# A change to a kernel

A Trainium2 kernel in Tile. Each change is traced through the code before it is run; then its result is given, and at the end why.

## The inputs

From the reference program:

~~~python
D_MODEL = 1024
BATCH = 1
SEQ = 1024
DEPTH = 1
GRID_W = 64
CTX_LEN = 256
D_SSD = D_MODEL
SSD_HEADDIM = 64
SSD_HEADS = D_SSD // SSD_HEADDIM
SSD_GROUPS = 4
SSD_HEADS_PER_GROUP = SSD_HEADS // SSD_GROUPS
SSD_STATE = 128
CONV_W = 5
CHUNK = 128
CONV_DIM = D_SSD + 2 * SSD_GROUPS * SSD_STATE
D_FOURIER = D_MODEL // 2
FOURIER_GROUPS = 4
FOURIER_CH = D_FOURIER // FOURIER_GROUPS
D_MIX = D_SSD + D_FOURIER
D_PROJ = D_SSD + CONV_DIM + 2 * SSD_HEADS + D_FOURIER
N_EXPERT_GROUPS = 4
EXPERTS_PER_GROUP = 8
N_EXPERTS = N_EXPERT_GROUPS * EXPERTS_PER_GROUP
TOP_K_INNER = 2
D_EXPERT = D_MODEL // 2
EXPERT_BLOCK = 128
EPS = 1e-6
kernel_name = 'hybrid_ssd_fourier_hmoe_dit_block'
_drawn_inputs = setup_inputs
def setup_inputs(seed: int = 0) -> dict:
    key = jax.random.key(seed)
    ks = jax.random.split(key, 26)
    f32 = jnp.float32
    def nrm(k, shape, scale):
        return jax.random.normal(k, shape, f32) * scale
    def gain(k, shape):
        return 1.0 + 0.05 * jax.random.normal(k, shape, f32)
    dt0 = jnp.exp(jax.random.uniform(ks[10], (DEPTH, 2, SSD_HEADS), f32,
                                     math.log(1e-3), math.log(1e-1)))
    dt_bias = dt0 + jnp.log(-jnp.expm1(-dt0))
    a_log = jnp.log(jax.random.uniform(ks[11], (DEPTH, 2, SSD_HEADS), f32, 1.0, 16.0))
    return {
        'x': nrm(ks[0], (BATCH, SEQ, D_MODEL), 1.0),
        'c': nrm(ks[1], (BATCH, D_MODEL), 1.0),
        'ctx': nrm(ks[2], (BATCH, CTX_LEN, D_MODEL), 1.0),
        'c_ctx': nrm(ks[3], (D_MODEL,), 1.0),
        'w_mod': nrm(ks[4], (DEPTH, D_MODEL, 6 * D_MODEL), D_MODEL ** -0.5),
        'b_mod': nrm(ks[5], (DEPTH, 6 * D_MODEL), 0.02),
        'norm1': gain(ks[6], (DEPTH, D_MODEL)),
        'w_in': nrm(ks[7], (DEPTH, D_MODEL, D_PROJ), D_MODEL ** -0.5),
        'conv_w': nrm(ks[8], (DEPTH, CONV_W, CONV_DIM), CONV_W ** -0.5),
        'conv_b': nrm(ks[9], (DEPTH, CONV_DIM), 0.02),
        'dt_bias': dt_bias,
        'a_log': a_log,
        'd_skip': gain(ks[12], (DEPTH, SSD_HEADS)),
        'ssd_norm': gain(ks[13], (DEPTH, D_SSD)),
        'w_four': nrm(ks[14], (DEPTH, FOURIER_GROUPS, FOURIER_CH, FOURIER_CH), FOURIER_CH ** -0.5),
        'w_out': nrm(ks[15], (DEPTH, D_MIX, D_MODEL), D_MIX ** -0.5),
        'norm2': gain(ks[16], (DEPTH, D_MODEL)),
        'w_rg': nrm(ks[17], (DEPTH, D_MODEL, N_EXPERT_GROUPS), D_MODEL ** -0.5),
        'b_rg': nrm(ks[18], (DEPTH, N_EXPERT_GROUPS), 0.01),
        'w_re': nrm(ks[19], (DEPTH, N_EXPERT_GROUPS, D_MODEL, EXPERTS_PER_GROUP), D_MODEL ** -0.5),
        'b_re': nrm(ks[20], (DEPTH, N_EXPERT_GROUPS, EXPERTS_PER_GROUP), 0.01),
        'w_eg': nrm(ks[21], (DEPTH, N_EXPERTS, D_MODEL, D_EXPERT), D_MODEL ** -0.5),
        'w_eu': nrm(ks[22], (DEPTH, N_EXPERTS, D_MODEL, D_EXPERT), D_MODEL ** -0.5),
        'w_ed': nrm(ks[23], (DEPTH, N_EXPERTS, D_EXPERT, D_MODEL), D_EXPERT ** -0.5),
        'final_norm': gain(ks[24], (D_MODEL,)),
    }
def setup_inputs(seed=0):
    import zlib
    import numpy as np
    out = dict(_drawn_inputs(seed))
    spreads = {}
    factors = {'d_skip': 5.047, 'b_rg': 3.161, 'b_re': 3.959}
    for name, (base, spread) in spreads.items():
        noise = np.random.default_rng([zlib.crc32(name.encode()), seed]).standard_normal(out[name].shape)
        drawn = base * np.exp(spread * noise) if base else spread * noise
        out[name] = jnp.asarray(drawn.astype(out[name].dtype))
    for name, factor in factors.items():
        out[name] = (out[name] * factor).astype(out[name].dtype)
    return out
~~~

## The kernel

This version passes the check below. Parts that the changes do not touch are left out, as marked.

~~~python
import itertools
from contextlib import ExitStack
import concourse.bass as bass
import concourse.tile as tile
from concourse import mybir
from concourse._compat import with_exitstack
F32 = mybir.dt.float32
F32R = mybir.dt.float32r
I32 = mybir.dt.int32
AF = mybir.ActivationFunctionType
ALU = mybir.AluOpType
AX = mybir.AxisListType
PSUM = bass.MemoryType.PSUM
DRAM = bass.MemoryType.DRAM
P = 128
D = 1024
KT = D // P
L = 1024
LC = 256
NQ = (L + LC) // P
NLAT = L // P
EPS = 1e-6
COL_XS, COL_B, COL_C, COL_DT, COL_F = 1024, 2048, 2560, 3072, 3104
# ... lines 24 to 31 stand in the diff
NRAW = 12
NPRE = (10, 12)
AHEAD = 2
NSPL = 4
# ... lines 36 to 38 left out
def block_kernel(ctx: ExitStack, tc: tile.TileContext, A):
    nc = tc.nc
    V, S, G, T = nc.vector, nc.scalar, nc.gpsimd, nc.tensor
    const = ctx.enter_context(tc.tile_pool(name="const", bufs=1))
    ps = ctx.enter_context(tc.tile_pool(name="ps", bufs=8, space=PSUM))
    dram = ctx.enter_context(tc.tile_pool(name="dram", bufs=1, space=DRAM))
# ... lines 45 to 47 left out
    def row_ap(ap, n, parts=P):
        return bass.AP(tensor=ap.tensor, offset=ap.offset, ap=[[0, parts], [1, n]])
    phase1 = ctx.enter_context(ExitStack())
    wctx = ctx.enter_context(ExitStack())
    stream = wctx.enter_context(tc.tile_pool(name="stream", bufs=2, side="right"))
    begin = ctx.enter_context(ExitStack())
    rows = begin.enter_context(tc.tile_pool(name="rows", bufs=1, side="right"))
    ident0 = rows.tile([P, P], F32, name="ident0")
    nc.scalar.dma_start(ident0, A["k_ident"])
# ... lines 57 to 61 left out
    rows_c = rows.tile([16, P], F32, name="rows_c")
    for i, nm in enumerate(("c", "c_ctx")):
        nc.scalar.dma_start(rows_c[8 * i:8 * i + 8, :],
                            bass.AP(tensor=A[nm].tensor, offset=A[nm].offset, ap=[[P, 8], [1, P]]))
    rows_a = rows.tile([P, P], F32, name="rows_a")
    r = 0
    for nm, n in (("norm1", 8), ("ssd_norm", 8), ("conv_b", 16), ("conv_w", 80), ("b_mod", 16)):
        src = A[nm]
# ... lines 70 to 72 left out
    cols = const.tile([P, 144], F32, name="cols")
# ... lines 74 to 92 left out
    neg_half = const.tile([P, 10], F32, name="neg_half")
    V.memset(neg_half, -0.5)
    ones = const.tile([P, P], F32, name="ones")
    V.memset(ones, 1.0)
    def rsqrt_mean(out, ssq, n, eps, pool):
        t = pool.tile([P, out.shape[1]], F32, name="rs_t", bufs=2)
        V.tensor_scalar(t, ssq, 1.0 / n, eps, op0=ALU.mult, op1=ALU.add)
        G.tensor_tensor(out, t, neg_half[:, : out.shape[1]], op=ALU.pow)
    nc.gpsimd.dma_start(sel4, A["k_sel4"])
    nc.gpsimd.dma_start(tri, A["k_tri"])
    dsk = const.tile([P, 8], F32, name="dsk")
    for j in range(2):
        nc.gpsimd.dma_start(dsk[64 * j:64 * j + 64, :],
                            bass.AP(tensor=A["d_skip"].tensor, offset=A["d_skip"].offset + j, ap=[[0, 64], [2, 8]]))
    x_in = A["x"][0]
    ctx_in = A["ctx"][0]
    w_mod = A["w_mod"][0]
    w_in = A["w_in"][0]
    main = phase1.enter_context(tc.tile_pool(name="main", bufs=1))
    amod = main.tile([P, 2, 8], F32, name="amod")
    bmod = main.tile([P, 2, 8], F32, name="bmod")
    h_hi = main.tile([P, KT, L], F32R, name="h_hi")
    h_lo = main.tile([P, KT, L], F32R, name="h_lo")
    four_d = dram.tile([4, P, L], F32, name="four_d")
    mod_d = dram.tile([4, D], F32, name="mod_d")
    H0_d = dram.tile([P, 4, 2, 256], F32, name="H0_d")
    order = [(c, P) for g in range(4) for c in (COL_XS + g * 256, COL_XS + g * 256 + P, COL_B + g * P)]
    order.append((COL_DT, 32))
# ... lines 121 to 123 left out
    for g in range(4):
        order += [(g * 256 + m * P, P) for m in range(2)]
        if g < 3:
            order += [(c, P) for c in group_cols(g + 1)]
    order += [(COL_F + g * P, P) for g in range(4)]
    ready = []
    nload = [0]
    def load_w():
        if nload[0] == len(order):
            return
        col, n = order[nload[0]]
        nload[0] += 1
        raw = stream.tile([P, KT, P], F32, name="w_raw")
        nc.sync.dma_start(raw[:, :, :n], w_in[:, col:col + n].rearrange("(k p) n -> p k n", p=P))
        hi = stream.tile([P, KT, P], F32R, name="w_hi")
        lo = stream.tile([P, KT, P], F32R, name="w_lo")
        S.activation(hi[:, :, :n], raw[:, :, :n], AF.Copy)
        G.tensor_tensor(lo[:, :, :n], raw[:, :, :n], hi[:, :, :n].bitcast(F32), op=ALU.subtract)
        ready.append((col, hi, lo))
    def next_w(col):
        if not ready:
            load_w()
        c, hi, lo = ready.pop(0)
        assert c == col
# ... lines 148 to 159 left out
    def hb(ap):
        return ap[:, :, None].to_broadcast([P, ap.shape[1], 64])
# ... lines 162 to 188 left out
    MW = 256
    def mod_rows(wp, slices, bufs=2, lag=1):
        def finish(s, acc, bm, n2):
            r, cs = s * MW // D, s * MW % D
            pt = bank((1, MW))
            T.matmul(pt, ones[:, 0:1], acc, start=True, stop=True)
            mr = wp.tile([1, MW], F32, name="mr")
            V.tensor_add(mr, pt, bm)
            if r == 2:
                V.scalar_tensor_tensor(mr, mr, 1.0, n2, op0=ALU.add, op1=ALU.mult)
            stores.append((mod_d[r:r + 1, cs:cs + MW], mr))
        prev, stores = [], []
        for s in slices:
            r, cs = s * MW // D, s * MW % D
# ... lines 203 to 270 left out
        S.activation(dhi, pt, AF.Identity, bias=bmod[:, j, k:k + 1], scale=amod[:, j, k:k + 1])
# ... lines 272 to 279 left out
    def mod_cols(n):
# ... lines 281 to 289 left out
        for i in range(KT):
            c0 = 16 * n + 2 * i
# ... lines 292 to 339 left out
    def latent_h():
        for hf in range(2):
# ... lines 342 to 345 left out
            for k in range(KT):
                if hf == 0 and k == 4:
                    norm_in(6, NQ)
                ts = slice(hf * 512, (hf + 1) * 512)
# ... lines 350 to 378 left out
    def dt_path(dp):
# ... lines 380 to 390 left out
        W = NQ * 32
# ... lines 392 to 400 left out
        S.activation(ex, ex, AF.Exp, scale=-1.0)
# ... lines 402 to 414 left out
        V.scalar_tensor_tensor(acc, acc, 2.0, sr, op0=ALU.add, op1=ALU.mult)
# ... lines 416 to 421 left out
        cs, tot = bank((P, W)), bank((P, W))
# ... lines 423 to 453 left out
    def context_states(cw):
        prev = None
        def finish(g, pss):
            h0 = cw.tile([P, 2, 256], F32, name="h0c")
            for d in range(2):
                V.tensor_mul(hv(h0[:, d, :]), hv(pss[0][:, d * 256:(d + 1) * 256]),
                             hb(dec[:, d, 1 if d == 0 else 0, 4 * g:4 * g + 4]))
                V.tensor_add(h0[:, d, :], h0[:, d, :], pss[1][:, d * 256:(d + 1) * 256])
            nc.sync.dma_start(H0_d[:, g], h0)
# ... lines 463 to 479 left out
    def proj_group(g, st):
# ... lines 481 to 483 left out
        for col, key in zip(group_cols(g), ("x0", "x1", "B", "C")):
# ... lines 485 to 487 left out
            dst = st["xs"][int(key[1])] if key[0] == "x" else st[key]
# ... lines 489 to 587 left out
    def ssd_group(g, st):
# ... lines 589 to 592 left out
        tok = gb.tile([P, NLAT, 384], F32, name="tok")
# ... lines 594 to 665 left out
        def gate(j, m):
# ... lines 667 to 669 left out
            ts = slice(j * 512, (j + 1) * 512)
# ... lines 671 to 676 left out
        last = NLAT - 1
# ... lines 678 to 713 left out
        yield inside(last)
# ... lines 715 to 721 left out
    begin.close()
    cwx.close()
    ga_ctx = ctx.enter_context(ExitStack())
    ga = ga_ctx.enter_context(tc.tile_pool(name="ga", bufs=1, side="right"))
    dtc = ctx.enter_context(ExitStack())
    dp = dtc.enter_context(tc.tile_pool(name="dtp", bufs=1))
    sp = dtc.enter_context(tc.tile_pool(name="csp", bufs=2))
    mdq = dtc.enter_context(tc.tile_pool(name="mdq", bufs=1))
    weave((chain(dt_path(dp), context_rest(), context_states(sp)), 38.0), (proj_group(0, sts[0]), 4 * TILE_W),
          (mod_rows(mdq, range(4, 12), 6, 2), 18.0))
    dtc.close()
    cstage.close()
    gb = ssd_ctx.enter_context(tc.tile_pool(name="gb", bufs=1))
    wk = ssd_ctx.enter_context(tc.tile_pool(name="wk", bufs=2))
    for g in range(4):
        nxt, w = [proj_z(g, sts[g])], 2
        if g < 3:
            nxt.append(proj_group(g + 1, sts[g + 1]))
# ... lines 740 to 744 left out
    ssd_ctx.close()
    phase1.close()
    late = ctx.enter_context(tc.tile_pool(name="late", bufs=1))
    g2row = late.tile([P, D], F32, name="g2row")
    NTAB = NE + NFIX + NX
# ... lines 750 to 755 stand in the diff
    iot = late.tile([P, NE], F32, name="iot")
# ... lines 757 to 763 stand in the diff
    gates = late.tile([P, NLAT, 2], F32, name="gates")
    base = late.tile([P, NLAT + 1, NE], F32, name="base")
    moe_ctx = ctx.enter_context(ExitStack())
    raw_pool = moe_ctx.enter_context(tc.tile_pool(name="raw", bufs=1))
    places_free = list(range(NRAW))
    def new_raw(shape, dt=F32):
        n = places_free.pop(0)
        return n, raw_pool.tile(shape, dt, name="e_raw", tag=f"e_raw{n}")
    phase2 = ctx.enter_context(ExitStack())
# ... lines 773 to 780 stand in the diff
    def load_wo(j, pool, tag, bufs, eng):
        n, k2 = j // 6, j % 6 * 2
        wo_raw[j] = pool.tile([P, 2, 512], F32, name="wo_raw", tag=tag, bufs=bufs)
        eng.dma_start(wo_raw[j], A["w_out"][0, k2 * P:(k2 + 2) * P, n * 512:(n + 1) * 512]
                      .rearrange("(k p) n -> p k n", p=P))
    def split_wo(j):
        w, raw = wo[j], wo_raw[j]
        if j % 6 < 4:
            for i in range(2):
                sn = sn_cols[:, j % 6 * 2 + i:j % 6 * 2 + i + 1]
                S.activation(w[:, 0, i], raw[:, i], AF.Copy, scale=sn)
                V.scalar_tensor_tensor(w[:, 1, i], raw[:, i], sn, w[:, 0, i].bitcast(F32), op0=ALU.mult,
                                       op1=ALU.subtract)
        else:
            S.activation(w[:, 0], raw, AF.Copy)
            V.tensor_tensor(w[:, 1], raw, w[:, 0].bitcast(F32), op=ALU.subtract)
    def tokens(g):
        edge, pab = specs.pop(g)
        ft = fo.tile([P, L], F32, name="ft", bufs=2)
# ... lines 800 to 832 left out
        G.tensor_tensor(mlo, mx, mhi.bitcast(F32), op=ALU.subtract)
# ... lines 834 to 836 left out
    def prep_rs(c):
        pr = bank((P, 1))
        T.matmul(pr, reds.pop(c), ones[:, 0:1], start=True, stop=True)
        rss[c] = opl.tile([P, 1], F32, name="rs")
        rsqrt_mean(rss[c], pr, D, 4 * EPS, opl)
# ... lines 842 to 868 left out
                load_ga(3 + i)
            yield 0.1
    weave((four_back(), 24.0), (prep_first(), 1.3))
# ... lines 872 to 877 stand in the diff
    nc.sync.dma_start(wr[:, :, 0:4], A["w_rg"][0].rearrange("(k p) g -> p k g", p=P))
    for g in range(4):
        nc.sync.dma_start(wr[:, :, 4 + 8 * g:12 + 8 * g], A["w_re"][0, g].rearrange("(k p) e -> p k e", p=P))
    br = op.tile([P, 36], F32, name="br")
    nc.sync.dma_start(br[:, 0:4], row_ap(A["b_rg"], 4))
    nc.sync.dma_start(br[:, 4:36], row_ap(A["b_re"], 32))
    mrows = op.tile([16, P], F32, name="mrows")
    nc.sync.dma_start(mrows, mod_d[1:3, :].rearrange("r (k p) -> (r k) p", p=P))
    def prep_four(c):
        split_mix(four_d, c, 4, ow)
        x1s[c] = ow.tile([P, D], F32, name="x1", bufs=3)
        return nc.sync.dma_start(x1s[c], x_in[c * P:(c + 1) * P, :])
    last_load = prep_four(0)
    for i in range(3, 6):
        load_wo(WO_ORDER[6 + i], ow, ("x1T", "x1T", "x1")[i - 3], (2, 2, 3)[i - 3], nc.sync)
# ... lines 893 to 896 left out
    for j, nm in ((0, "g1row"), (2, "a2row"), (1, "s2row")):
        row[j] = op.tile([P, D], F32, name=nm)
        with tc.issue_after(last_load.ins):
            nc.sync.dma_start(row[j], mod_d[j:j + 1, :].to_broadcast([P, D]))
# ... lines 901 to 903 left out
    def router_weights():
# ... lines 905 to 907 left out
        V.tensor_tensor(wra, wr, mcol[:, 8:16, None].to_broadcast([P, KT, 36]), op=ALU.mult)
        pt = bank((P, 36))
        for k in range(KT):
            T.matmul(pt, mcol[:, k:k + 1].to_broadcast([P, P]), wr[:, k, :], start=(k == 0), stop=(k == KT - 1))
        V.tensor_add(br, br, pt)
# ... lines 913 to 922 stand in the diff
    MT = 0.65
    def product(units):
        for c, n, part in units:
            if (c, 8) in mh:
                parts[c] = mh.pop((c, 8)) + mh.pop((c, 4))
                sq2s[c] = ow.tile([P, 2], F32, name="sq2", bufs=3)
            ks = range(8, 12) if part else range(0, 8)
            pt = acc[n, part] = bank()
            if (c, n, part) == (NLAT - 1, 1, 1):
                t = ow.tile([P, 512], F32, name="mixt")
                V.tensor_scalar_mul(t, acc[n, 0], rss[c])
                mix_in(c, slice(n * 512, (n + 1) * 512), t)
# ... lines 935 to 940 left out
            if part:
                cs = slice(n * 512, (n + 1) * 512)
                t = ow.tile([P, 512], F32, name="mixt")
                if (c, n, part) == (NLAT - 1, 1, 1):
                    for i in range(2):
                        ci = slice(n * 512 + i * 256, n * 512 + (i + 1) * 256)
# ... lines 947 to 949 left out
                else:
                    S.activation(t, acc[n, 0], AF.Copy, scale=rss[c])
                    V.tensor_add(t, t, pt)
                    mix_in(c, cs, t)
                S.activation(t, x1s[c][:, cs], AF.Square, accum_out=sq2s[c][:, n:n + 1])
    def second_norm(c):
        ts = slice(c * P, (c + 1) * P)
        x1, sq2 = x1s[c], sq2s[c]
        nc.sync.dma_start(xb[ts, :], x1)
        V.tensor_add(sq2[:, 0:1], sq2[:, 0:1], sq2[:, 1:2])
        rsqrt_mean(sq2[:, 1:2], sq2[:, 0:1], D, EPS, ow)
    def second_mod(c):
        ts = slice(c * P, (c + 1) * P)
        x1, sq2 = x1s[c], sq2s[c]
# ... lines 964 to 970 left out
    def turn(c, halves=(0, 1)):
        if 0 in halves:
            x1Ts[c] = ow.tile([P, KT, P], F32, name="x1T")
# ... lines 974 to 980 left out
    def router(c, halves=(0, 1)):
# ... lines 982 to 989 left out
        if c % 2 == 0:
            lgs[c // 2] = ow.tile([P, 2, 36], F32, name="lg")
        lg = lgs[c // 2]
        V.scalar_tensor_tensor(lg[:, c % 2], pt, sq2s[c][:, 1:2], br, op0=ALU.mult, op1=ALU.add)
    def rt(n, name):
        return ow.tile([P, 2, n], F32, name=name, bufs=1)
    def bc(ap, n):
        return ap.to_broadcast([P, 2, n])
    def io(n):
        return iot[:, None, 0:n].to_broadcast([P, 2, n])
    def first_max(vals, n, name):
        m = rt(1, name + "_m")
        V.tensor_reduce(m, vals, axis=AX.X, op=ALU.max)
        t = rt(n, name + "_t")
        V.tensor_tensor(t, vals, bc(m, n), op=ALU.is_lt)
        V.scalar_tensor_tensor(t, t, 64.0, io(n), op0=ALU.mult, op1=ALU.add)
# ... lines 1006 to 1011 stand in the diff
        lgg = lg[:, :, 0:4]
        mg, ig = first_max(lgg, 4, "fg")
        eg = rt(4, "eg")
# ... lines 1015 to 1017 left out
        V.tensor_reduce(pg, eg, axis=AX.X, op=ALU.add)
        V.reciprocal(pg, pg)
        og = rt(4, "og")
        V.tensor_tensor(og, io(4), bc(ig, 4), op=ALU.is_equal)
        sl4 = ow.tile([P, 2, 4, 8], F32, name="sl4", bufs=1)
        V.tensor_tensor(sl4, lg[:, :, 4:36].rearrange("p c (g e) -> p c g e", g=4),
                        og[:, :, :, None].to_broadcast([P, 2, 4, 8]), op=ALU.mult)
        sl = rt(8, "sl")
        V.tensor_reduce(sl, sl4.rearrange("p c g e -> p c e g"), axis=AX.X, op=ALU.add)
# ... lines 1027 to 1030 left out
        V.tensor_tensor(o1, io(8), bc(i1, 8), op=ALU.is_equal)
# ... lines 1032 to 1036 left out
        V.tensor_tensor(o2, io(8), bc(i2, 8), op=ALU.is_equal)
        zs = rt(1, "zs")
        V.tensor_reduce(zs, es, axis=AX.X, op=ALU.add)
        V.reciprocal(zs, zs)
        V.tensor_tensor(es, es, bc(zs, 8), op=ALU.mult)
        pj = rt(2, "pj")
        st8 = rt(8, "st8")
        for j, o in enumerate((o1, o2)):
            V.tensor_tensor(st8, es, o, op=ALU.mult)
            V.tensor_reduce(pj[:, :, j:j + 1], st8, axis=AX.X, op=ALU.add)
        ps2 = rt(1, "ps2")
        V.tensor_reduce(ps2, pj, axis=AX.X, op=ALU.add)
        V.reciprocal(ps2, ps2)
        V.tensor_tensor(ps2, ps2, pg, op=ALU.mult)
        V.tensor_tensor(gates[:, c0:c0 + 2, :], pj, bc(ps2, 2), op=ALU.mult)
# ... lines 1052 to 1054 left out
        ohr = oh[:, c0:c0 + 2]
# ... lines 1056 to 1060 left out
    def places(r):
        c0 = 2 * r
        ohr = oh[:, c0:c0 + 2]
        bothf = boths.pop(r).rearrange("p c e -> p (c e)")
# ... lines 1065 to 1067 left out
        for i in range(2):
            V.tensor_add(base[:, c0 + i + 1, :], base[:, c0 + i, :], pp[:, (2 + i) * NE:(3 + i) * NE])
        pos = rt(NE, "pos")
        V.tensor_add(pos, base[:, c0:c0 + 2, :], pp[:, 0:2 * NE].rearrange("p (c e) -> p c e", e=NE))
        pm = ow.tile([P, 2, 2, NE], F32, name="pm", bufs=1)
# ... lines 1073 to 1079 stand in the diff
        ohs = ow.tile([P, 2, 2, P], F32, name="ohs", bufs=1)
        for i in range(2):
            for j in range(2):
                V.tensor_scalar(ohs[:, i, j], iotp, posj[:, c0 + i, j:j + 1], None, op0=ALU.is_equal)
        slotp[r] = ohs, rv
    def tables_of(r):
        ohs, rv = slotp.pop(r)
# ... lines 1087 to 1095 left out
    w_g, w_u, w_d = A["w_eg"][0], A["w_eu"][0], A["w_ed"][0]
    def load_part(e, i):
        w = (w_g, w_u, w_d)[i // 2]
        w = w[e] if isinstance(e, int) else w[bass.ds(e, 1)].rearrange("o k n -> (o k) n")
        place, raw = new_raw([P, 4, 512])
        if i < 4:
            load = nc.sync.dma_start(raw, w.rearrange("(p k) n -> p k n", p=P)[:, i % 2 * 4:i % 2 * 4 + 4, :])
        else:
            load = nc.sync.dma_start(raw.rearrange("p (k j) n -> p k (j n)", j=2),
                                     w[i % 2 * 2 * P:(i % 2 + 1) * 2 * P, :].rearrange("(k p) n -> p k n", p=P))
        loads.append(load.ins)
        if len(loads) > AHEAD:
            tc.add_manual_dep(load.ins, loads[-1 - AHEAD].name,
                              mybir.DependencyInfo(mybir.DependencyClass.Sync, mybir.DependencyReason.DATA),
# ... lines 1110 to 1121 stand in the diff
        b, f, f2 = group
        return [(b, 0), (f, 0), (f, 1), (b, 1), (f2, 0), (f2, 1), (b, 2), (f, 2), (f2, 2)]
    seq = [(st, 2 * u + i) for g in groups for st, u in units_of(g) for i in range(2)]
    weights, regs = {}, {}
    def load_ahead(upto=NE, n=None):
        for j in range(len(weights), n or len(seq)):
            st, i = seq[j]
            if st >= upto or not places_free:
                break
            if st >= K0 and st not in regs:
                col = steps[st][0]
                regs[st] = nc.values_load(perm[0:1, col:col + 1], engines=[mybir.EngineType.SP], min_val=0,
                                          max_val=NE - 1)
            weights[st, i] = load_part(regs.get(st, st), i)
# ... lines 1136 to 1141 stand in the diff
    mid_c = [[(c, n, part) for n in range(2) for part in range(2)] for c in range(1, N1)]
    last_c = [(c, n, part) for n in range(2) for c in (N1, N1 + 1) for part in range(2)]
    def end_tile(c):
        second_norm(c)
        if c < NLAT - 1:
            second_mod(c)
        if c + 2 < NLAT:
# ... lines 1149 to 1151 left out
    def at(t, f, *args):
        tasks.append((t, f, args))
# ... lines 1154 to 1176 left out
    for i, dt in enumerate(itertools.chain(*(product(u) for u in (first_c, *mid_c, last_c)))):
        now += dt
        if i % 4 == 3:
            next(g2gen, None)
        while tasks and tasks[0][0] <= now + 0.01:
            _, f, args = tasks.pop(0)
            f(*args)
    second_norm(NLAT - 1)
# ... lines 1185 to 1188 left out
    nc.sync.dma_start(g2row, mod_d[3:4, :].to_broadcast([P, D]))
    load_ahead(K0, NPRE[0])
    turn(NLAT - 1, [1])
    router(NLAT - 1, [1])
    route(3)
    second_mod(NLAT - 1)
    load_ahead(K0, NPRE[1])
# ... lines 1196 to 1201 stand in the diff
    def tmp(shape, name, dt=F32):
        return mp.tile(shape, dt, name=name, bufs=1)
    def sums(row, name):
        t = tmp([P, 2, NE], name)
        V.tensor_copy(t[:, 0], row)
        for i, d in enumerate((1, 2, 4, 8, 16)):
            a, b = t[:, i % 2], t[:, (i + 1) % 2]
            V.tensor_copy(b[:, 0:d], a[:, 0:d])
            V.tensor_add(b[:, d:], a[:, d:], a[:, 0:NE - d])
        return t[:, 1]
# ... lines 1212 to 1224 stand in the diff
        V.scalar_tensor_tensor(key, base[0:NE, NLAT, :], float(NE), iot[0:NE], op0=ALU.mult, op1=ALU.subtract)
        V.tensor_scalar(key[:, 0:K0], iot[0:NE, 0:K0], -1.0, -float(NE), op0=ALU.mult, op1=ALU.add)
        kc, rc = tmp([NE, 1], "rk_kc"), tmp([NE, 1], "rk_rc")
        V.tensor_mul(t, key, eye)
        V.tensor_reduce(kc, t, axis=AX.X, op=ALU.add)
        V.tensor_scalar(t, key, kc, None, op0=ALU.is_gt)
        V.tensor_reduce(rc, t, axis=AX.X, op=ALU.add)
# ... lines 1232 to 1238 stand in the diff
        tt = tmp([NE, 2 * P], "rk_tt")
        V.tensor_copy(tt, pt)
        pp = bank((P, 3 * NE))
        T.matmul(pp[0:1, 2 * NE:], pc, pm, start=True, stop=True)
        for i in range(2):
            T.matmul(pp[:, i * NE:(i + 1) * NE], tt[:, i * P:(i + 1) * P], pm, start=True, stop=True)
# ... lines 1245 to 1250 stand in the diff
        for v, g in itertools.groupby([2 * P] * NFIX + ROWS[NFIX:]):
            m = len(list(g))
            V.memset(cap[:, r:r + m], float(v))
# ... lines 1254 to 1256 left out
        V.tensor_reduce(cc, cap, axis=AX.X, op=ALU.add)
        return rc, cc
    def more_tables(rc, cc):
        t = tmp
        NO = NFIX + NX
        pr = bank((P, 2 * NE))
        for i, c in enumerate((rc, cc)):
            T.matmul(pr[:, i * NE:(i + 1) * NE], c.to_broadcast([NE, P]), ident[0:NE, 0:NE], start=True, stop=True)
# ... lines 1265 to 1267 left out
        ovi = t([P, NE], "ovi", I32)
        V.tensor_sub(ov, base[:, NLAT, :], rk[:, 1])
        V.tensor_scalar_add(ovi, ov, 127.0)
        V.tensor_scalar(ovi, ovi, 7, None, op0=ALU.arith_shift_right)
        V.tensor_copy(ov, ovi)
        V.tensor_scalar_max(ov, ov, 0.0)
        inc = sums(ov, "rk_c2")
# ... lines 1275 to 1281 stand in the diff
        V.tensor_reduce(oc, cmp, axis=AX.X, op=ALU.add)
        yield
        po = bank((1, NX))
        T.matmul(po, oc, ident[0:NX, 0:NX], start=True, stop=True)
        oef = t([1, NX + 1], "oef")
        V.tensor_copy(oef[:, 0:NX], po)
        V.tensor_copy(oef[:, NX:], inc[0:1, NE - 1:NE])
        V.tensor_copy(noe, oef)
        yield
        N2 = NLAT * 2
# ... lines 1292 to 1294 left out
        for i, row in enumerate((rk[:, 0], rk[:, 1], ob)):
            x = t([P, N2], f"ovx{i}")
            V.tensor_tensor(om, ohn, row[:, None, :].to_broadcast([P, N2, NE]), op=ALU.mult)
            V.tensor_reduce(x[:, :, None], om, axis=AX.X, op=ALU.add)
            xs3.append(x)
            yield
        xr, xc, xo = xs3
        V.tensor_sub(xc, posj.rearrange("p c j -> p (c j)"), xc)
        bi, bf = t([P, N2], "ovbi", I32), t([P, N2], "ovbf")
        V.tensor_copy(bi, xc)
        V.tensor_scalar(bi, bi, 7, None, op0=ALU.arith_shift_right)
        V.tensor_copy(bf, bi)
        slot = t([P, N2], "ovsl")
        V.scalar_tensor_tensor(slot, bf, -128.0, xc, op0=ALU.mult, op1=ALU.add)
        xq, g2 = t([P, N2], "ovxq"), t([P, N2], "ovg2")
        V.scalar_tensor_tensor(xq, xo, NFIX + 1.0, bf, op0=ALU.add, op1=ALU.add)
        V.scalar_tensor_tensor(xq, bf, 0.0, xq, op0=ALU.is_ge, op1=ALU.mult)
        V.tensor_scalar(g2, xr, float(NFIX), None, op0=ALU.is_lt)
        V.scalar_tensor_tensor(g2, bf, -1.0, g2, op0=ALU.is_equal, op1=ALU.mult)
# ... lines 1314 to 1321 stand in the diff
        for m in range(0, N2, 4):
            px = bank((P, 2 * NO))
            for n in range(m, m + 4):
                ohx = mp.tile([P, NO], F32, name="ohx")
                V.tensor_scalar(ohx, iot[:, 0:NO], xq[:, n:n + 1], None, op0=ALU.is_equal)
                ohs = mp.tile([P, P], F32, name="ohs")
                V.tensor_scalar(ohs, iotp, slot[:, n:n + 1], None, op0=ALU.is_equal)
                rv = mp.tile([P, 2, NO], F32, name="rv")
                V.tensor_scalar_mul(rv[:, 0], ohx, tv[:, n:n + 1])
                V.tensor_scalar_mul(rv[:, 1], ohx, gf[:, n:n + 1])
                T.matmul(px, ohs, rv.rearrange("p a b -> p (a b)"), start=(n == m), stop=(n == m + 3))
            if m:
                V.tensor_add(acc, acc, px)
            else:
# ... lines 1336 to 1341 stand in the diff
        lo = mp.tile([P, 2, 512], F32R, name="e_lo", bufs=NSPL)
        w = raw[:, k:k + 2, :]
        S.activation(hi, w, AF.Copy)
        V.tensor_tensor(lo, w, hi.bitcast(F32), op=ALU.subtract)
        return hi, lo
    def kind_of(cols):
        return "three" if len(cols) > 1 else "two" if rows_of(cols[0]) in TWO else "one"
    def turned(src, kind, name, kt):
        n = src.shape[0]
        def new(part, m, dt):
            t = mp.tile([P, kt, P], dt, name=name + part, tag=name, bufs=XBUFS[name])
            return t.rearrange("p k t -> p (k t)")[:, 0:kt * m].rearrange("p (k t) -> p k t", t=m)
        whole = None
        if kind == "one":
            whole = new("w", n, F32)
        elif kind == "two":
# ... lines 1358 to 1361 left out
        for j in range(0, kt, 4):
            pt = bank((P, 4 * n))
            for i in range(4):
                T.transpose(pt[:, i * n:(i + 1) * n], src[:, (j + i) * P:(j + i + 1) * P], ident[:n, :n])
            pt = pt.rearrange("p (k t) -> p k t", t=n)
            if kind == "one":
# ... lines 1368 to 1371 left out
        return (whole,) if kind == "one" else (hi, lo, whole)
    def mm(out, kind, x, k, w, i, first, last):
        if kind == "one":
            T.matmul(out, x[0][:, k, :], w[:, i, :], start=first, stop=last)
            return
        xh, xl, both = x
        if kind == "three":
            T.matmul(out, xh[:, k, :], w[0][:, i, :], start=first, stop=False)
            T.matmul(out, xh[:, k, :], w[1][:, i, :], start=False, stop=False)
            T.matmul(out, xl[:, k, :], w[0][:, i, :], start=False, stop=last)
            return
        low = lambda: T.matmul(out[0:xh.shape[2]], xh[:, k, :], w[1][:, i, :], start=False, stop=False)
        if last:
            low()
        T.matmul(out, both[:, k, :], w[0][:, i, :], start=first, stop=last)
        if not last:
            low()
    def rows_bank(kind, x):
        return bank(((x[2] if kind == "two" else x[0]).shape[2], 512))
# ... lines 1391 to 1397 left out
    def half_up(kind, xs, st, i0, mid):
        pts = [rows_bank(kind, x) for x in xs]
        for k2 in range(0, KT, 2):
            part = i0 + k2 // 4
            raw = weights[st, part][1]
            w = raw[:, k2 % 4:k2 % 4 + 2, :] if kind == "one" else split(raw, k2 % 4)
            for x, pt in zip(xs, pts):
                for i in range(2):
                    mm(pt, kind, x, k2 + i, w, i, k2 + i == 0, k2 + i == KT - 1)
            if k2 % 4:
                done(st, part)
            if k2 == 4:
# ... lines 1410 to 1416 stand in the diff
            w = raw[:, k % 2 * 2:k % 2 * 2 + 2, :] if kind == "one" else split(raw, k % 2 * 2)
            for n in range(2):
                for a, pt in zip(as_, pts[n]):
                    mm(pt, kind, a, k, w, n, k == 0, k == 3)
            if k % 2:
                done(st, 4 + k // 2)
            if k == 1:
                mid()
        for n in range(2):
            ns = slice(n * 512, (n + 1) * 512)
            for col, y, pt in zip(cols, ys, pts[n]):
                m = rows_of(col)
# ... lines 1429 to 1437 stand in the diff
        return t
    def up_prod(t, pu):
        n = t.shape[0]
        a = mp.tile([P, 512], F32, name="e_a", tag="e_t", bufs=5)[:n]
        V.tensor_mul(a, t, folded(pu, a))
        return a
    class Expert:
        def __init__(self, st, cols):
            self.st, self.cols, self.kind = st, cols, kind_of(cols)
        def fetch(self):
            self.rows = [gather(c) for c in self.cols]
        def turn_x(self):
            self.xs = [turned(x, self.kind, "xe", KT) for x in self.rows]
        def turn_a(self):
            self.ats = [turned(a, self.kind, "ae", 4) for a in self.as_]
        def unit(self, u, mid):
            if u == 0:
                pg = half_up(self.kind, self.xs, self.st, 0, mid)
                self.ts = [up_gate(p, rows_of(c)) for p, c in zip(pg, self.cols)]
            elif u == 1:
# ... lines 1458 to 1468 stand in the diff
        regs[e] = nc.values_load(first[:, e:e + 1], engines=[mybir.EngineType.SP], min_val=0, max_val=NE - 1)
    load_ahead(K0)
    tables = more_tables(*rank_experts())
# ... lines 1472 to 1477 stand in the diff
            for _ in tables:
                pass
        for st in then:
            experts[st].fetch()
        units = units_of(group)
# ... lines 1483 to 1501 stand in the diff
            more_expert = Expert(NE + j, [col])
            more_expert.fetch()
            more_expert.turn_x()
            for u in range(3):
# ... lines 1506 to 1528 stand in the diff
    t = {}
    t["k_ident"] = np.eye(P, dtype=np.float32)
    le = (i[:, None] <= i[None, :])
    t["k_tri"] = np.stack([le, le.T], 1).astype(np.float32)
    t["k_sel4"] = np.tile(np.eye(2, dtype=np.float32), (2, 1))
    t["k_mask"] = (np.stack([~le, ~le.T], 1) * np.float32(-1e30)).astype(np.float32)
    n = np.arange(P)
    ang = 2 * np.pi * (n[:, None] * n[None, :] % P) / P
    t["k_dft"] = (np.stack([np.cos(ang), np.sin(ang)], 1) / np.sqrt(L * P)).astype(np.float32)
    n = np.arange(256)
    tab = np.zeros((4, 2, P, 256))
    for q, (f, odd) in enumerate(((np.cos, 0), (np.cos, 1), (np.sin, 0), (np.sin, 1))):
        tab[q] = f((2 * np.pi / L) * (n[:, None] * (2 * n[None, :] + odd) % L)).reshape(2, P, 256)
    t["k_tab"] = np.ascontiguousarray(tab.transpose(2, 0, 1, 3)).astype(np.float32)
    t["k_alt"] = np.where(n % 2 == 0, 1.0, -1.0).astype(np.float32)[None]
# ... lines 1544 to 1552 stand in the diff
        "d_skip", "ssd_norm", "w_four", "w_out", "norm2", "w_rg", "b_rg", "w_re", "b_re", "w_eg", "w_eu", "w_ed",
        "final_norm"]
def kernel(**inputs):
    import numpy as np
    import concourse.bacc as bacc
    from concourse.bass_utils import run_bass_kernel_spmd
    nc = bacc.Bacc("TRN2", target_bir_lowering=False, num_devices=1)
    arrays = {n: np.ascontiguousarray(inputs[n]) for n in _INS}
    arrays.update(_tables())
    A = {}
    feed = {}
    for n, a in arrays.items():
        feed[f"in_{n}"] = a
        A[n] = nc.dram_tensor(f"in_{n}", a.shape, mybir.dt.from_np(a.dtype), kind="ExternalInput").ap()
    A["out"] = nc.dram_tensor("out_0", (1, L, D), F32, kind="ExternalOutput").ap()
    with tile.TileContext(nc) as tc:
        block_kernel(tc, A)
    r = run_bass_kernel_spmd(nc, [feed], core_ids=[0])
    return r.results[0]["out_0"]
~~~

## The check

Each version is built for the chip and then run in the instruction-level simulator with its race detector on. The run must end, and the outputs must be finite and agree with the reference within bounds. A version can fail by a data race, a semaphore race, a deadlock, NaN or inf, wrong values, a read of memory that it has not written, or a refusal by the build. The simulator fills memory that was never written with NaN and refuses most reads of bytes that still belong to an earlier tile. Tile gives a tile its slot at its first write; tiles of one tag take their slots in the order in which the code first writes them, while other ready work may be reordered; a deadlock over slots is found when the kernel is built. The race detector takes semaphore waits and drains, with what follows from them, as order. Queue order serves between TensorE's matmuls and transposes, except in the row-tile case below; on another engine it does not order a compute instruction's write after an earlier compute instruction's read, whatever the distance. It also counts as data races, when nothing orders them, two engines on one PSUM bank and 32-partition quadrant, reads included; two matmuls from different row tiles of one tiling mode into one bank and quadrant; and two Pool instructions in which different Q7 cores both read or both write the same 16 partitions, the cores being counted from each operand's start partition. A wait on an engine's compute instruction covers its earlier compute instructions. Most reads of SBUF or PSUM bytes last written under another tensor's name are refused, padding included.

## Change 1, to the kernel above

~~~diff
--- before.py
+++ after.py
@@ -24,8 +24,9 @@
 NE = 32
 K0 = 2
 NFIX = 3
-BIG = (3, 4, 5, 0, 6, 7, 1, 8, 9, 2, 10, 11)
-FEW = (2, 1, 2, 1, 2, 1, 1, 2, 1, 1, 2, 2)
+BIG = (3, 4, 5, 0, 6, 7, 1, 8, 9, 2, 10)
+FEW = (2, 1, 2, 1, 2, 2, 1, 2, 1, 2, 2)
+LAST = 11
 ROWS = [128] * 8 + [96] * 4 + [64] * 12 + [32] * 6 + [128] * K0
 TWO = (64, 32)
 NX = 20
@@ -750,6 +751,7 @@
     gate_t = late.tile([P, NTAB], F32, name="gate_t")
     tabs = late.tile([P, 2 * NE], F32, name="tabs")
     idx_t = late.tile([P, NTAB], I32, name="idx_t")
+    idx_x = late.tile([P, NTAB], I32, name="idx_x")
     perm = late.tile([1, NE], I32, name="perm")
     first = late.tile([1, K0], I32, name="first")
     noe = late.tile([1, NX + 1], I32, name="noe")
@@ -757,7 +759,7 @@
     nc.scalar.dma_start(iot, A["k_iota"])
     iotp = late.tile([P, P], F32, name="iotp")
     nc.scalar.dma_start(iotp, A["k_iotp"])
-    sid = late.tile([P, 2, NLAT + 1], F32, name="sid")
+    sid = late.tile([P, 2, 2 * NLAT], F32, name="sid")
     nc.scalar.dma_start(sid, A["k_tok"])
     oh = late.tile([P, NLAT, 2, NE], F32, name="oh")
     posj = late.tile([P, NLAT, 2], F32, name="posj")
@@ -773,8 +775,9 @@
     opl = phase2.enter_context(tc.tile_pool(name="opl", bufs=2))
     fo_ctx = ctx.enter_context(ExitStack())
     fo = fo_ctx.enter_context(tc.tile_pool(name="fo", bufs=1, side="right"))
-    xb = dram.tile([L + P, D], F32, name="xb")
-    hb2 = dram.tile([L + P, D], F32, name="hb2")
+    xb = dram.tile([L, D], F32, name="xb")
+    hb2 = dram.tile([L, D], F32, name="hb2")
+    yb = dram.tile([2 * L, D], F32, name="yb")
     wo = [new_raw([P, 2, 2, 512], F32R)[1] for _ in range(NRAW)]
     places_free.extend(range(NRAW))
     wo_raw = {}
@@ -872,6 +875,8 @@
     fo_ctx.close()
     ga_ctx.close()
     wctx.close()
+    xgp = moe_ctx.enter_context(tc.tile_pool(name="xgp", bufs=1, side="right"))
+    xgs = [xgp.tile([P, D], F32, name=f"xg{i}") for i in range(2)]
     op = phase2.enter_context(tc.tile_pool(name="op", bufs=1, side="right"))
     ow = phase2.enter_context(tc.tile_pool(name="ow", bufs=2, side="right"))
     wr = op.tile([P, KT, 36], F32, name="wr")
@@ -913,10 +918,8 @@
     strict = op.tile([P, P], F32, name="strict")
     V.tensor_sub(strict, tri[:, 0, :], ident)
     V.memset(base[:, 0, :], 0.0)
-    zero = ow.tile([P, D], F32, name="zero", tag="x1T")
-    G.memset(zero, 0.0)
-    nc.scalar.dma_start(xb[L:L + P, :], zero)
-    nc.scalar.dma_start(hb2[L:L + P, :], zero)
+    for t in xgs:
+        G.memset(t, 0.0)
     def mix_in(c, cs, t):
         V.tensor_mul(t, t, g1row[:, cs])
         V.tensor_add(x1s[c][:, cs], x1s[c][:, cs], t)
@@ -1006,6 +1009,8 @@
         ix = rt(1, name + "_i")
         V.tensor_reduce(ix, t, axis=AX.X, op=ALU.min)
         return m, ix
+    def token_rows(cs):
+        V.tensor_scalar(idx_x[:, cs], idx_t[:, cs], 4 * L - 1 - L, None, op0=ALU.bitwise_and)
     def route(r):
         c0 = 2 * r
         lg = lgs.pop(r)
@@ -1073,7 +1078,7 @@
         V.tensor_tensor(pm, ohr, pos[:, :, None, :].to_broadcast([P, 2, 2, NE]), op=ALU.mult)
         V.tensor_reduce(posj[:, c0:c0 + 2, :], pm, axis=AX.X, op=ALU.add)
         tv = rt(2, "tv")
-        V.tensor_tensor(tv, sid[:, 0, c0:c0 + 2, None].to_broadcast([P, 2, 2]), posj[:, c0:c0 + 2, :], op=ALU.subtract)
+        V.tensor_tensor(tv, sid[:, 0, 2 * c0:2 * c0 + 4].rearrange("p (c j) -> p c j", j=2), posj[:, c0:c0 + 2, :], op=ALU.subtract)
         rv = ow.tile([P, 2, 2, 2, NE], F32, name="rv", bufs=1)
         V.tensor_tensor(rv[:, :, :, 1], ohr, gates[:, c0:c0 + 2, :, None].to_broadcast([P, 2, 2, NE]), op=ALU.mult)
         V.tensor_tensor(rv[:, :, :, 0], ohr, tv[:, :, :, None].to_broadcast([P, 2, 2, NE]), op=ALU.mult)
@@ -1110,12 +1115,18 @@
                               reason="loads in flight")
         return place, raw
     steps = [[NE - K0 + e] for e in range(K0)]
+    steps_last = NE - 1
     groups = [list(range(K0))]
-    few = iter(range(len(BIG), NE - K0))
+    few = iter(range(LAST + 1, NE - K0))
     for r, m in zip(BIG, FEW):
         groups.append(list(range(len(steps), len(steps) + 1 + m)))
         steps += [[r, NE + r] if r < NFIX else [r]] + [[next(few)] for _ in range(m)]
+    groups.append([len(steps)])
+    steps.append([LAST])
+    assert len(steps) == NE
     def units_of(group):
+        if len(group) == 1:
+            return [(group[0], u) for u in range(3)]
         if len(group) == 2:
             b, f = group
             return [(b, 0), (f, 0), (b, 1), (f, 1), (b, 2), (f, 2)]
@@ -1136,6 +1147,8 @@
     def done(st, i):
         places_free.append(weights[st, i][0])
         load_ahead()
+        if len(weights) == len(seq):
+            load_fins()
     CW = 24 * MT
     N1 = NLAT - 2
     first_c = [(0, n, part) for part in range(2) for n in range(2)]
@@ -1196,6 +1209,7 @@
     places(3)
     tables_of(3)
     V.tensor_scalar(idx_t[:, NE - K0:NE], tabs[:, 0:K0], sid[:, 1, 0:1], None, op0=ALU.add)
+    token_rows(slice(NE - K0, NE))
     V.tensor_copy(gate_t[:, NE - K0:NE], tabs[:, NE:NE + K0])
     phase2.close()
     mp = moe_ctx.enter_context(tc.tile_pool(name="moe", bufs=2))
@@ -1212,13 +1226,15 @@
     def rows_of(col):
         return ROWS[col] if col < NE else P
     last_gather = [None]
-    def gather(col):
-        n = rows_of(col)
-        xg = mp.tile([P, D], F32, name="xg", bufs=3)
-        i = G.indirect_dma_start(out=xg[:n], out_offset=None, in_=hb2,
-                                 in_offset=bass.IndirectOffsetOnAxis(ap=idx_t[:n, col:col + 1], axis=0))
+    taken = itertools.count()
+    def rows_at(src, idx, n, last=L - 1):
+        xg = xgs[next(taken) % len(xgs)]
+        i = G.indirect_dma_start(out=xg[:n], out_offset=None, in_=src, bounds_check=last, oob_is_err=False,
+                                 in_offset=bass.IndirectOffsetOnAxis(ap=idx[:n], axis=0))
         last_gather[0] = i.ins
         return xg[:n]
+    def gather(col):
+        return rows_at(hb2, idx_x[:, col:col + 1], rows_of(col))
     def rank_experts():
         eye = ident[0:NE, 0:NE]
         key, t = tmp([NE, NE], "rk_k"), tmp([NE, NE], "rk_t")
@@ -1232,7 +1248,7 @@
         pm = tmp([NE, NE], "rk_p")
         V.tensor_scalar(pm, iot[0:NE], rc, None, op0=ALU.is_equal)
         pc = tmp([NE, 1], "rk_pc")
-        V.tensor_scalar_add(pc, sid[0:NE, 1, 0:1], -float(L))
+        V.tensor_scalar_add(pc, sid[0:NE, 1, 0:1], -2.0 * L)
         pt = bank((NE, 2 * P))
         for i in range(2):
             T.transpose(pt[:, i * P:(i + 1) * P], tabs[:, i * NE:(i + 1) * NE], ident)
@@ -1245,6 +1261,7 @@
         n = NE - K0
         V.tensor_copy(perm, pp[0:1, 2 * NE:])
         V.tensor_scalar(idx_t[:, 0:n], pp[:, 0:n], sid[:, 1, 0:1], None, op0=ALU.add)
+        token_rows(slice(0, n))
         V.tensor_copy(gate_t[:, 0:n], pp[:, NE:NE + n])
         cap = tmp([NE, NE], "rk_cap")
         r = 0
@@ -1275,7 +1292,7 @@
         ob = t([P, NE], "ob")
         V.tensor_sub(ob, inc, ov)
         cmp, oc, pj = t([NX, NE], "cmp"), t([NX, 1], "oc"), t([NX, 1], "opj")
-        V.tensor_scalar_add(pj, sid[0:NX, 1, 0:1], -float(L))
+        V.tensor_scalar_add(pj, sid[0:NX, 1, 0:1], -2.0 * L)
         V.tensor_scalar(cmp, ob[0:NX], pj, None, op0=ALU.is_le)
         V.scalar_tensor_tensor(cmp, inc[0:NX], pj, cmp, op0=ALU.is_gt, op1=ALU.mult)
         V.tensor_mul(cmp, cmp, iot[0:NX])
@@ -1314,8 +1331,7 @@
         V.scalar_tensor_tensor(g2, xr, 1.0, g2, op0=ALU.add, op1=ALU.mult)
         V.scalar_tensor_tensor(xq, xq, -1.0, g2, op0=ALU.add, op1=ALU.add)
         tv = t([P, N2], "ovtv")
-        V.tensor_tensor(tv.rearrange("p (c j) -> p c j", j=2), sid[:, 0, 0:NLAT, None].to_broadcast([P, NLAT, 2]),
-                        slot.rearrange("p (c j) -> p c j", j=2), op=ALU.subtract)
+        V.tensor_sub(tv, sid[:, 0], slot)
         yield
         gf = gates.rearrange("p c j -> p (c j)")
         acc = t([P, 2 * NO], "ovacc")
@@ -1336,6 +1352,7 @@
                 V.tensor_copy(acc, px)
             yield
         V.tensor_scalar(idx_t[:, NE:], acc[:, 0:NO], sid[:, 1, 0:1], None, op0=ALU.add)
+        token_rows(slice(NE, NTAB))
         V.tensor_copy(gate_t[:, NE:], acc[:, NO:])
     def split(raw, k):
         hi = mp.tile([P, 2, 512], F32R, name="e_hi", bufs=NSPL)
@@ -1410,7 +1427,10 @@
                 mid()
         return pts
     def down(kind, cols, as_, st, mid):
-        ys = [mp.tile([P, D], F32, name="e_y", bufs=2)[:rows_of(col)] for col in cols]
+        if st == steps_last:
+            ys = [mp.tile([P, D], F32, name="e_yl", tag="e_lo", bufs=NSPL)[:rows_of(col)] for col in cols]
+        else:
+            ys = [mp.tile([P, D], F32, name="e_y", bufs=2)[:rows_of(col)] for col in cols]
         pts = [[rows_bank(kind, a) for a in as_] for _ in range(2)]
         for k in range(4):
             raw = weights[st, 4 + k // 2][1]
@@ -1429,9 +1449,12 @@
                 V.scalar_tensor_tensor(y[:, ns], folded(pt, y[:, ns]), gate_t[:m, col:col + 1], g2row[:m, ns],
                                        op0=ALU.mult, op1=ALU.mult)
         return list(zip(cols, ys))
-    def add_rows(col, y):
-        G.indirect_dma_start(out=xb, out_offset=bass.IndirectOffsetOnAxis(ap=idx_t[:rows_of(col), col:col + 1], axis=0),
-                             in_=y, in_offset=None, compute_op=ALU.add)
+    def put_rows(dst, idx, col, y, last):
+        return G.indirect_dma_start(
+            out=dst, out_offset=bass.IndirectOffsetOnAxis(ap=idx[:rows_of(col), col:col + 1], axis=0), in_=y,
+            in_offset=None, bounds_check=last, oob_is_err=False)
+    def keep_rows(col, y):
+        put_rows(yb, idx_t, col, y, 2 * L - 1)
     def up_gate(pg, n):
         t = mp.tile([P, 512], F32, name="e_t", bufs=5)[:n]
         S.activation(t, folded(pg, t), AF.Silu)
@@ -1458,11 +1481,15 @@
                 pu = half_up(self.kind, self.xs, self.st, 2, mid)
                 self.as_ = [up_prod(t, p) for t, p in zip(self.ts, pu)]
             else:
-                for col, y in down(self.kind, self.cols, self.ats, self.st, mid):
-                    add_rows(col, y)
+                self.ys = down(self.kind, self.cols, self.ats, self.st, mid)
+                if self.st != steps_last:
+                    for col, y in self.ys:
+                        keep_rows(col, y)
     experts = [Expert(st, cols) for st, cols in enumerate(steps)]
     for st in groups[0]:
         experts[st].fetch()
+    xgs.append(mp.tile([P, D], F32, name="xg", bufs=1))
+    V.memset(xgs[-1], 0.0)
     for e in range(K0):
         with tc.issue_after(last_gather[0]):
             G.memset(first[:, e:e + 1], e)
@@ -1472,6 +1499,57 @@
     load_ahead()
     for st in groups[0]:
         experts[st].turn_x()
+    out = A["out"][0]
+    fin_x, fin_y, stores = {}, {}, []
+    fn = []
+    def norm_rows(src, n):
+        o = mp.tile([P, D], F32, name="fin_o", tag="e_hi", bufs=NSPL)[:n]
+        sq2 = mp.tile([P, 2], F32, name="fsq")
+        S.activation(o, src, AF.Square, accum_out=sq2[:n, 0:1])
+        t = mp.tile([P, 1], F32, name="fin_t")[:n]
+        V.tensor_scalar(t, sq2[:n, 0:1], 1.0 / D, EPS, op0=ALU.mult, op1=ALU.add)
+        G.tensor_tensor(sq2[:n, 1:2], t, neg_half[:n, 0:1], op=ALU.pow)
+        V.scalar_tensor_tensor(o, src, sq2[:n, 1:2], fn[0][:n], op0=ALU.mult, op1=ALU.mult)
+        return o
+    def load_fin(c):
+        place, raw = new_raw([P, 2, D])
+        if c < NLAT:
+            nc.sync.dma_start(raw, xb[c * P:(c + 2) * P].rearrange("(c p) n -> p c n", p=P))
+            fin_x[c], fin_x[c + 1] = raw[:, 0], raw[:, 1]
+        else:
+            nc.sync.dma_start(raw, yb.rearrange("(j t) n -> t j n", j=2)[(c - NLAT) * P:(c - NLAT + 1) * P])
+            fin_y[c - NLAT] = raw, place
+    def load_fins():
+        if not fn and not todo_first:
+            fn.append(mp.tile([P, D], F32, name="fn", tag="e_lo", bufs=NSPL))
+            nc.sync.dma_start(fn[0], row_ap(A["final_norm"], D))
+        while places_free and fin_todo and (fin_todo[0] < NLAT or not todo_first):
+            load_fin(fin_todo.pop(0))
+    todo_first = [True]
+    fin_todo = [*range(0, NLAT, 2), *range(NLAT, 2 * NLAT)]
+    def fin(c):
+        y, place = fin_y.pop(c)
+        x = fin_x.pop(c)
+        V.tensor_add(x, x, y[:, 0])
+        V.tensor_add(x, x, y[:, 1])
+        places_free.append(place)
+        load_fins()
+        stores.append(nc.scalar.dma_start(out[c * P:(c + 1) * P, :], norm_rows(x, P)))
+    def other_rows(col):
+        n = rows_of(col)
+        V.tensor_scalar(idx_o, idx_t[:, col:col + 1], L, None, op0=ALU.bitwise_xor)
+        x = rows_at(xb, idx_x[:, col:col + 1], n)
+        V.tensor_add(x, x, rows_at(yb, idx_o, n, 2 * L - 1))
+        return x
+    def finish(col, y, s):
+        V.tensor_add(s, s, y)
+        put = put_rows(out, idx_x, col, norm_rows(s, rows_of(col)), L - 1)
+        for st in stores:
+            tc.add_manual_dep(put.ins, st.ins.name,
+                              mybir.DependencyInfo(mybir.DependencyClass.Sync, mybir.DependencyReason.DATA),
+                              reason="rows written before")
+        stores[:] = [put]
+    idx_o = late.tile([P, 1], I32, name="idx_o")
     for n, group in enumerate(groups):
         then = groups[n + 1] if n + 1 < len(groups) else []
         if any(len(steps[st]) > 1 for st in then):
@@ -1483,19 +1561,35 @@
         at_mid = {}
         for st in group:
             u = units.index((st, 1)) + 1
-            at_mid.setdefault(u, []).append(experts[st].turn_a)
+            if then:
+                at_mid.setdefault(u, []).append(experts[st].turn_a)
         for i, st in enumerate(then):
             at_mid.setdefault(max(len(units) - len(group) + i - 1, 0), []).append(experts[st].turn_x)
         for i, (st, u) in enumerate(units):
             def mid():
                 for f in at_mid.get(i, []):
                     f()
+                if not then:
+                    for c in ((0,), (3, 4), (5, 6))[u]:
+                        fin(c)
+            if not then and u == 2:
+                experts[st].turn_a()
             experts[st].unit(u, mid)
             if n or i > 2:
                 next(tables, None)
-    n_more = nc.values_load(noe[0:1, NX:NX + 1], min_val=0, max_val=NX)
+            if not then and u == 0:
+                fin(1)
+                fin(2)
+                s = other_rows(LAST)
+        if len(then) == 1:
+            todo_first.clear()
+            load_fins()
+            n_more = nc.values_load(noe[0:1, NX:NX + 1], min_val=0, max_val=NX)
+    fin(7)
     def more(j):
         with tc.If(n_more > j):
+            if j == 0:
+                keep_rows(*experts[-1].ys[0])
             e = nc.values_load(noe[0:1, j:j + 1], min_val=0, max_val=NE - 1)
             col = NE + NFIX + j
             weights.update({(NE + j, i): load_part(e, i) for i in range(6)})
@@ -1506,23 +1600,11 @@
                 if u == 2:
                     more_expert.turn_a()
                 more_expert.unit(u, lambda: None)
+            finish(*more_expert.ys[0], other_rows(col))
             if j + 1 < NX:
                 more(j + 1)
+    finish(*experts[-1].ys[0], s)
     more(0)
-    moe_ctx.close()
-    fp = ctx.enter_context(tc.tile_pool(name="fin", bufs=NLAT))
-    fn = fp.tile([P, D], F32, name="fn", bufs=1)
-    nc.scalar.dma_start(fn, row_ap(A["final_norm"], D))
-    for c in range(NLAT):
-        ts = slice(c * P, (c + 1) * P)
-        xo = fp.tile([P, D], F32, name="xo")
-        nc.sync.dma_start(xo, xb[ts, :])
-        o = fp.tile([P, D], F32, name="o")
-        sq2 = fp.tile([P, 2], F32, name="fsq")
-        S.activation(o, xo, AF.Square, accum_out=sq2[:, 0:1])
-        rsqrt_mean(sq2[:, 1:2], sq2[:, 0:1], D, EPS, fp)
-        V.scalar_tensor_tensor(o, xo, sq2[:, 1:2], fn, op0=ALU.mult, op1=ALU.mult)
-        nc.scalar.dma_start(A["out"][0, ts, :], o)
 def _tables():
     import numpy as np
     i = np.arange(P)
@@ -1544,9 +1626,9 @@
     t["k_iota"] = np.tile(np.arange(NE, dtype=np.float32), (P, 1))
     t["k_iotp"] = np.tile(np.arange(P, dtype=np.float32), (P, 1))
     p = np.arange(P, dtype=np.float32)[:, None]
-    tok = np.zeros((P, 2, NLAT + 1), np.float32)
-    tok[:, 0, :NLAT] = np.arange(NLAT) * P + p - L
-    tok[:, 1] = L + p
+    tok = np.zeros((P, 2, 2 * NLAT), np.float32)
+    tok[:, 0] = np.arange(2 * NLAT) // 2 * P + p + np.arange(2 * NLAT) % 2 * L - 2 * L
+    tok[:, 1] = 2 * L + p
     t["k_tok"] = tok
     return t
 _INS = ["x", "c", "ctx", "c_ctx", "w_mod", "b_mod", "norm1", "w_in", "conv_w", "conv_b", "dt_bias", "a_log",
~~~

### Trace

1. Hunks in order.
 - `BIG`, `FEW` and `LAST` regroup the experts.
 - `idx_x` and a wider `sid` are added.
 - `xb` and `hb2` lose their pad rows, and DRAM `yb` [2048, 1024] appears.
 - `xgs` is two right-side tiles, memset by Pool; a third comes from `mp`. The zero pad writes go.
 - `token_rows` derives `idx_x`. `tv` now carries the choice j.
 - `steps_last` and a one-member group are added. `done` calls `load_fins`.
 - `gather` takes a bounds check. `down` can put y under tag `e_lo`.
 - `add_rows` becomes `keep_rows` into `yb`.
 - `fin`, `other_rows` and `finish` replace the closing loop. `more` gains `keep_rows` and `finish`. `k_tok` is rebuilt.

2. Do the steps count out? `FEW` sums to 2+1+2+1+2+2+1+2+1+2+2 = 18, and `range(LAST + 1, NE - K0)` is 12..29, which is 18. The total is 2+11+18+1 = 32, which the assert wants. `LAST` is rank 11 with 96 rows, so `kind_of` gives "one".

3. Are the indices right? For choice j of a token, `tok[:, 0]` holds token + j·1024 − 2048. `tv` subtracts the slot and `tok[:, 1]` adds 2048 + p, which leaves token + j·1024. An empty slot gives 2048 + p. The mask `4 * L - 1 - L` is 3071, which clears only bit 10: 1024 + token becomes token, and 2048 + p stays above 1023 and is skipped. The xor with 1024 gives the other choice's row, or 3072 + p, past 2047. `-2.0 * L` restores p in `pc` and `pj`. The operands are int32 with an integer immediate. These agree.

4. Can skipped gather rows expose unwritten SBUF? `xgs[0]` and `xgs[1]` get `G.memset(t, 0.0)` before the first two fetches, and `V.memset(xgs[-1], 0.0)` precedes the third take. Later stale rows are finite values under the same tile's name. Gather destinations are covered.

5. Do raw places run out? Four `fin_x` places are never returned, which leaves 8 of 12. When the last group starts, 6 hold weights, 4 hold x pairs and 2 hold y tiles 0 and 1. `done(st, 0)` frees one for tile 2, and each `fin` appends its own place. The trips `fin(0)`, then 1 and 2, then 3 and 4, then 5 and 6, then 7 find their tiles loaded. After that, `more` needs 6 of 8. This closes by count.

6. Do the shared tags hold? `fn` and `e_yl` take two of four `e_lo` slots. Both are made late: `fn` only once `todo_first` is clear, `e_yl` in the last step. From there the kind is "one" (96 rows, and 128 in `more`), so `raw[:, ...]` is used without `split`. `fin_o` in `e_hi` is 4 KiB, as `hi` is. No slot is needed from a live tile.

7. Are the output writes ordered? `out` is written by `nc.scalar.dma_start` in `fin` and by `put_rows` in `finish`. `finish` adds a Sync dependency from every entry of `stores`, then sets `stores[:] = [put]`, so each later put waits for the previous one. Eight stores, the `fin(7)` one included, precede the first `finish`. The added Pool `pow` instructions and V adds work on tiles, whose semaphores Tile sets.

8. Is `load_fins` reached before its definition? `done` runs inside `unit`, after the definition. In `more`, `weights` exceeds `seq` and the call is skipped. The names are defined in time.

9. Who writes every `yb` row before `load_fin` reads it? Writers of `yb` are `keep_rows` in `Expert.unit`, under `if self.st != steps_last`, and `keep_rows(*experts[-1].ys[0])` inside `more(0)`. `yb` is new in this diff, so all its uses are printed, and there is no fill. After group 10 the code runs `todo_first.clear()` and `load_fins()`, and `load_fin` reads `yb` rows of a whole 128-token tile for both choices: `[P, 2, D]`. The LAST expert (rank 11 by count) owns up to 96 (token, j) rows that are not written at that point. Rows of overflow slots are written only under `tc.If(n_more > j)`.

10. Does rank 11 have any tokens? There are 2048 assignments over 32 experts, a mean of 64. Ranks follow descending counts after the two fixed experts, so rank 11 is normally populated. Its assigned rows lie in some of the eight tiles, so some of the eight reads cover unwritten DRAM bytes for this input.

11. What becomes of those bytes? They are NaN in the simulator. If the load passes them on, `V.tensor_add(x, x, y[:, 0])`, or the add of `y[:, 1]`, takes them, then `Square` with `accum_out`, the Pool `pow` and the final scale carry NaN per partition. The store would then place NaN rows in `out`, and `finish` with `idx_x` would then overwrite exactly LAST's token rows. An overflow token would be overwritten again in `more`. The final output would therefore be finite and correct in value: partitions are separate rows and no cross-partition operation mixes them.

12. Does that rescue the version? The check counts a read of memory not yet written as a failure in itself, whatever is overwritten later. The read is not conditional on a schedule: nothing in program order writes those rows first. NaN on the way would be the next symptom, in the same tile's add. The Trainium skill does not say how such a DRAM read is treated.

13. Weighing: index arithmetic, slots, places and output order close by lines. The unwritten `yb` rows are certain on every schedule and come first, at the `load_fin` DMA or its first consumer. The remaining doubt is whether DRAM bytes that are repaired later are tolerated, in which case the values come out right. The forecast is a failure by a read of never-written memory.

Verdict before the run: it reads memory that it has not written, or goes out of bounds (chance of passing: 30 in 100).

### Result

The version produced NaN or inf.

~~~text
NonfiniteError: yb_5532 has 14336 nan elements, 5.46875%
~~~

## Trying a fix

Step 9 found this. The 14336 NaN elements of `yb_5532` are 14 rows of 1024; 5.46875% is 14 of the 256 rows in one `[P, 2, D]` load. `yb` needs defined rows before any scatter; a zero fill also covers rows of overflow slots.

~~~diff
--- before.py
+++ after.py
@@ -921,4 +921,6 @@
     for t in xgs:
         G.memset(t, 0.0)
+    for c in range(2 * NLAT):
+        nc.scalar.dma_start(yb[c * P:(c + 1) * P, :], xgs[c % 2])
     def mix_in(c, cs, t):
         V.tensor_mul(t, t, g1row[:, cs])
~~~

Sixteen stores of 128 rows cover all 2048 rows of `yb`. They precede every gather into `xgs` and every scatter in program order, and both are tiles that Tile tracks. Unwritten choices then add zero, and `finish` later replaces those rows of `out`. No space is added. The remaining risk is a fault that the NaN stopped from showing, such as the xor index, the ordered stores to `out`, or the nested blocks of `more`. Chance of passing: 79 in 100.

The patched version passed the check.

The run passed: the NaN report on `yb` is gone and no second fault follows. The patch cures the fault for the check by giving every row of `yb` a zero before any scatter. It adds sixteen stores, and the first scatter to `yb` and the first gathers into `xgs` now also wait for the fill. None of the change is undone. The patched version was not run on a chip.

## Why change 1 failed

The deciding rule comes from the text of the check and the message: never-written memory holds NaN, and NaN met on the way fails the check, even where the rows of `out` that it would reach are replaced later. Before the change the closing loop read `xb`, whose token rows `second_norm` had written whole and whose pad rows were zeroed; the scatters only added to them.

On a chip. Only the checker objects to this; by the code and the pages no harm to the result on a chip follows (not run).

The trace in hindsight. The cause was reached, in steps 9 to 11; the kind of report was not. Step 12's "NaN on the way would be the next symptom" is false: the NaN in `yb` was the report itself, with no refusal before it. Step 10's "Ranks follow descending counts after the two fixed experts" is also false: `key[:, 0:K0]` becomes −32 and −33, below every other key (at least −31), so those two rank last, 30 and 31. Rank 11 remains populated, as the NaN rows suggest. Step 9's "After group 10" is loose: `len(then) == 1` first holds at index 11 of `groups`, the group of `BIG`'s last rank, since index 0 holds the two fixed experts; nothing else in the step depends on it. The first result settles step 13's doubt: rows overwritten in `out` later are not excused. Step 11's finite final output was not seen in the failing version. The patched version passed with the indices, places, tags and output order of steps 3 to 7 untouched.

To carry over. When a change replaces accumulation into an initialised DRAM buffer with scattered writes to a new one, list the rows written before each read of it; a row corrected later in the output still fails the check if its source is read without ever having been written.
